# A change to a kernel

A Trainium2 kernel in raw Bass. Each change is traced through the code before it is run; then its result is given, and at the end why.

## The inputs

From the reference program:

~~~python
D_MODEL = 1024
BATCH = 1
SEQ = 512
DEPTH = 1
GLA_HEADS = 4
GLA_QK = D_MODEL // 2
GLA_V = D_MODEL
GLA_DK = GLA_QK // GLA_HEADS
GLA_DV = GLA_V // GLA_HEADS
GLA_LOWRANK = 16
GLA_LOGIT_NORM = 16.0
HGRN_EXPAND = 128
HGRN_HEADS = D_MODEL // HGRN_EXPAND
HGRN_K = D_MODEL
HGRN_V = D_MODEL
HGRN_DV = HGRN_V // HGRN_HEADS
D_FF = ((8 * D_MODEL // 3 + 255) // 256) * 256
CONV_W = 3
CHUNK = 64
EPS = 1e-6
IN_SIZES = (GLA_QK, GLA_QK, GLA_V, GLA_V, GLA_LOWRANK,
            HGRN_K, HGRN_K, HGRN_V, HGRN_V, D_MODEL, D_MODEL)
D_IN = sum(IN_SIZES)
kernel_name = "hybrid_gla_hgrn2_convffn_adaln"
_drawn_inputs = setup_inputs
def setup_inputs(seed: int = 0) -> dict:
    key = jax.random.key(seed)
    ks = jax.random.split(key, 20)
    def nrm(k, shape, scale):
        return jax.random.normal(k, shape, jnp.float32) * scale
    return {
        "x": nrm(ks[0], (BATCH, SEQ, D_MODEL), 1.0),
        "c": nrm(ks[1], (BATCH, D_MODEL), 1.0),
        "w_ada": nrm(ks[2], (DEPTH, D_MODEL, 6 * D_MODEL), 0.5 * D_MODEL ** -0.5),
        "b_ada": nrm(ks[3], (DEPTH, 6 * D_MODEL), 0.02),
        "norm_mix_w": 1.0 + nrm(ks[4], (DEPTH, D_MODEL), 0.02),
        "w_in": nrm(ks[5], (DEPTH, D_MODEL, D_IN), D_MODEL ** -0.5),
        "w_gk2": nrm(ks[6], (DEPTH, GLA_LOWRANK, GLA_QK), GLA_LOWRANK ** -0.5),
        "b_gk2": nrm(ks[7], (DEPTH, GLA_QK), 0.1),
        "gla_norm_w": 1.0 + nrm(ks[8], (DEPTH, GLA_DV), 0.02),
        "hgrn_lb": nrm(ks[9], (DEPTH + 1, HGRN_K), 0.1),
        "hgrn_norm_w": 1.0 + nrm(ks[10], (DEPTH, HGRN_DV), 0.02),
        "w_out": nrm(ks[11], (DEPTH, D_MODEL, D_MODEL), D_MODEL ** -0.5),
        "norm_ffn_w": 1.0 + nrm(ks[12], (DEPTH, D_MODEL), 0.02),
        "w_up": nrm(ks[13], (DEPTH, D_MODEL, 2 * D_FF), D_MODEL ** -0.5),
        "conv_w": nrm(ks[14], (DEPTH, CONV_W, 2 * D_FF), CONV_W ** -0.5),
        "conv_b": nrm(ks[15], (DEPTH, 2 * D_FF), 0.02),
        "w_down": nrm(ks[16], (DEPTH, D_FF, D_MODEL), D_FF ** -0.5),
        "final_norm_w": 1.0 + nrm(ks[17], (D_MODEL,), 0.02),
    }
def setup_inputs(seed=0):
    import zlib
    import numpy as np
    out = dict(_drawn_inputs(seed))
    spreads = {}
    factors = {'b_ada': 2.736,
     'norm_mix_w': 8.0,
     'w_gk2': 2.728,
     'b_gk2': 8.0,
     'gla_norm_w': 27.145,
     'hgrn_lb': 8.0,
     'hgrn_norm_w': 22.985,
     'norm_ffn_w': 22.748,
     'conv_b': 21.99,
     'final_norm_w': 8.503}
    for name, (base, spread) in spreads.items():
        noise = np.random.default_rng([zlib.crc32(name.encode()), seed]).standard_normal(out[name].shape)
        drawn = base * np.exp(spread * noise) if base else spread * noise
        out[name] = __import__('jax').numpy.asarray(drawn.astype(out[name].dtype))
    for name, factor in factors.items():
        out[name] = (out[name] * factor).astype(out[name].dtype)
    return out
~~~

## The kernel

This version passes the check below. Parts that the changes do not touch are left out, as marked.

~~~python
from contextlib import ExitStack
import concourse.bass as bass
from concourse import mybir
F32 = mybir.dt.float32
F32R = mybir.dt.float32r
BF16 = mybir.dt.bfloat16
U32 = mybir.dt.uint32
ALU = mybir.AluOpType
ACT = mybir.ActivationFunctionType
P = 128
D = 1024
T = 512
KT = D // P
TT = T // P
CHUNK = 64
NCH = T // CHUNK
# ... lines 17 to 38 left out
U_DOWN = U_UP + 2 * FT
U_END = U_DOWN + FT
RING, RAW = 6, 3
AHEAD = 4
LAST = 18
S_A, S_HQ, S_B = 8, 12, 14
N_ACT, N_DVE = 16, 10
B_PROJ, B_MISC, B_STATE, B_O = 0, 2, 4, 6
V_BANKS = (0, 1, 4, 5)
OUT_BANKS = (0, 1, 4, 5)
TAKE_AFTER = (0, 1, 3, 5)
MISC_Z = 2
# ... lines 51 to 57 stand in the diff
V_TAP0, V_TAP1, V_TAP2 = 128, 172, 256
PIECES = KT // 2
SUMS_AFTER = {(0, 0): 1, (1, 2): 2, (3, 2): 3}
TURN_AFTER = {(0, 1): 1, (1, 3): 2, (3, 3): 3}
def slot(u):
    return u % RING
def raw_slot(u):
    return (u - AHEAD) % RAW
def raw_count(u):
    return (u - AHEAD) // RAW + 1
def act_count(n):
    return n + 1 if n < S_HQ else n - 1
# ... lines 70 to 89 left out
def build(nc, x, c, w_ada, b_ada, norm_mix_w, w_in, w_gk2, b_gk2, gla_norm_w, hgrn_lb, hgrn_norm_w,
          w_out, norm_ffn_w, w_up, conv_w, conv_b, w_down, final_norm_w, out):
    ctx = ExitStack()
    with ctx:
        def sem(name):
            return ctx.enter_context(nc.semaphore(name))
# ... lines 96 to 101 left out
        w_hi = sb("w_hi", [P, RING, KT, P], F32R)
        w_lo = sb("w_lo", [P, RING, KT, P], F32R)
        h_hi = sb("h_hi", [P, KT, T], F32R)
        h_lo = sb("h_lo", [P, KT, T], F32R)
        vecs = sb("vecs", [P, 3 * P])
        ada = sb("ada", [P, 48])
        ident = sb("ident", [P, P])
        ones = sb("ones", [P, P])
        cols = sb("cols", [P, 64])
        eps_c, one_c = cols[:, 0:1], cols[:, 1:2]
        c_act = cols[:, 2:10]
        a_mix = cols[:, 10:18]
# ... lines 114 to 120 stand in the diff
        lrT = sb("lrT", [P, T])
        gk2 = sb("gk2", [P, T])
        gk2_g = sb("gk2_g", [P, P])
        scan_mask = sb("scan_mask", [P, T], BF16)
        causal = sb("causal", [P, P])
        init = ExitStack()
        si = sbuf(init)
        xT = si("xT", [P, KT, T])
        rows = si("rows", [P, 3, P])
        c_row = si("c_row", [KT, P])
        c_rep = si("c_rep", [P, KT, 32])
# ... lines 132 to 141 left out
        sm = sbuf(mix)
        merged = sm("merged", [P, KT, T])
        ada_w = sm("ada_w", [P, 2, D])
        ada_acc = sm("ada_acc", [P, D])
        v = sm("v", [P, TT, 4 * P])
        qs = sm("qs", [P, 2, T])
        ks = sm("ks", [P, 2, T])
        qe = sm("qe", [P, 2, T])
        kp = sm("kp", [P, 2, T])
        bcum = sm("bcum", [P, 2, T])
        d_ref = sm("d_ref", [P, 2, T])
        d_last = sm("d_last", [P, 2, T])
        lg = sm("lg", [P, 2, T])
# ... lines 155 to 163 stand in the diff
        rms = sm("rms", [P, 3 * TT])
        rn = sm("rn", [P, 3 * TT])
        gnw_b = sm("gnw_b", [P, 2 * P])
        hnw_b = sm("hnw_b", [P, P])
        mix.close()
        sf = sbuf(ctx)
        prod = sf("prod", [P, FT, T])
        hres = sf("hres", [P, KT, T])
        hres_tok = sf("hres_tok", [P, TT, D])
        conv = sf("conv", [P, 6, T])
        n_tmp = sf("n_tmp", [P, 2, T])
# ... lines 175 to 181 left out
        ps = ctx.enter_context(nc.psum_tensor("ps", [P, 8, T], F32))
# ... lines 183 to 198 left out
        mask_made = sem("mask_made")
# ... lines 200 to 227 left out
        taken_act = sem("taken_act")
        taken_dve = sem("taken_dve")
        ada_used = sem("ada_used")
        ada_made = sem("ada_made")
        gk2_made = sem("gk2_made")
        z_done = sem("z_done")
        z_made = sem("z_made")
        soft_step = sem("soft_step")
        ln_made = sem("ln_made")
        sig_made = sem("sig_made")
        la_made = sem("la_made")
# ... lines 239 to 244 stand in the diff
        kT_made = sem("kT_made")
        scored = sem("scored")
        sT_made = sem("sT_made")
        u_done = sem("u_done")
        state_made = sem("state_made")
        o_done = sem("o_done")
        sq_made = sem("sq_made")
        rn_made = sem("rn_made")
        nw_in = sem("nw_in")
        nw_made = sem("nw_made")
        sides_made = sem("sides_made")
        gated = sem("gated")
        rms_made = sem("rms_made")
        y_made = sem("y_made")
# ... lines 259 to 288 left out
        fin_weighed = sem("fin_weighed")
        fin_made = sem("fin_made")
        fin_last_act = sem("fin_last_act")
        fin_last_dve = sem("fin_last_dve")
        def unit_view(w):
            return w[0].rearrange("(k p) c -> p k c", p=P)
        win_v, wout_v, wup_v, wada_v = map(unit_view, (w_in, w_out, w_up, w_ada))
        wdown_v = w_down[0].rearrange("(f p) n -> f p n", p=P)
        def prod_wait(eng, g, n):
            m, gg = (n - 2, g) if n >= 2 else (n - 2 + NU, g - 1)
            if m < S_A:
# ... lines 300 to 308 stand in the diff
            sp.dma_start(c_row[:], c[0].rearrange("(r p) -> r p", p=P)).then_inc(c_in, 16)
            for t in range(TT):
                sp.dma_start(x_tok[:, t], x[0, t * P:(t + 1) * P, :]).then_inc(x_in[t], 16)
            for i in range(PIECES):
                if i >= 2:
                    sp.wait_ge(ada0_summed, i - 1)
                for a in range(2):
                    c0 = a * D + 2 * i * P
                    sp.dma_start(ada_w0[:, i % 2, :, a], wada_v[:, :, c0:c0 + 2 * P]).then_inc(ada0_in[i], 16)
                for a in range(2):
                    c0 = VALUES[2 * a][0]
# ... lines 320 to 326 left out
            def ada_loads(g, ms):
                for m in ms:
# ... lines 329 to 332 left out
                    sp.dma_start(ada_w[:, m % 2], wada_v[:, m, bass.ds(g * D + 2 * D, D)]
                                 ).then_inc(ada_in[m % 2], 16)
            def group_loads(g, first):
                for n in range(NU):
# ... lines 337 to 339 left out
                    if first and n == S_A:
                        sp.dma_start(gnw_b[:], gla_norm_w.to_broadcast([P, 2 * P])).then_inc(nw_in, 16)
                        sp.dma_start(hnw_b[:], hgrn_norm_w.to_broadcast([P, P])).then_inc(nw_in, 16)
                    if not (first and n < AHEAD):
                        load(u, win_v[:, :, bass.ds(g * step + c0, P)],
# ... lines 345 to 354 left out
            for j in range(KT):
                load(U_OUT + j, wout_v[:, :, j * P:(j + 1) * P], U_OUT + j - RAW + 1)
                if j == 5:
# ... lines 358 to 362 left out
                    sp.dma_start(fw_b[:], final_norm_w.rearrange("(a d) -> a d", a=1).to_broadcast([P, D])
                                 ).then_inc(fw_in, 16)
                if j == 7:
                    sp.wait_ge(gf_saved, 16)
                    sp.dma_start(gf_b[:], gf_dram.rearrange("(a d) -> a d", a=1).to_broadcast([P, D])
                                 ).then_inc(gf_in, 16)
            with sp.Fori(0, 7) as r:
                for m in range(6):
                    u = U_UP + m
                    load(u, wup_v[:, :, bass.ds(r * 3 * P + (m // 2) * P + (m % 2) * D_FF, P)],
# ... lines 373 to 376 left out
            with sp.Fori(0, 3) as r:
                for m in range(6):
                    u = U_DOWN + m
                    load(u, wdown_v[bass.ds(r * 6 + m, 1)].rearrange("a p n -> (a p) n"), r * 6 + u - RAW + 1)
# ... lines 381 to 386 left out
            for half, made in ((1, fin_last_dve), (0, fin_last_act)):
                sp.wait_ge(made, 1)
                d = slice(half * T, (half + 1) * T)
                sp.dma_start(out[0, (TT - 1) * P:T, d], prod[:, 4 + 2 * (TT - 1) + half]).then_inc(out_done, 16)
            sp.wait_ge(out_done, 16 * (TT + 1))
        @block.gpsimd
        def _(pool):
# ... lines 394 to 397 left out
                               pattern=[[-1, P]], channel_multiplier=1).then_inc(const_made, 1)
            pool.memset(w_lr[:], 0.0).then_inc(w_lr_zero, 1)
            pool.memset(gk2[:], 0.0).then_inc(gk2_zero, 1)
            pool.wait_ge(w_lr_zero, 1)
            pool.dma_start(w_lr[:, :, 0:LOWRANK], win_v[:, :, GLR:GLR + LOWRANK]).then_inc(w_lr_in, 16)
            pool.wait_ge(gk2_zero, 1)
            for j in range(4):
                pool.dma_start(gk2[32 * j:32 * j + LOWRANK, :], w_gk2[0]).then_inc(gk2_in, 16)
            pool.memset(scan_mask[:], 1.0).then_inc(mask_made, 1)
            pool.memset(causal[:], 1.0).then_inc(mask_made, 1)
            pool.wait_ge(mask_made, 2)
# ... lines 409 to 416 stand in the diff
                s = h % 2
# ... lines 418 to 423 stand in the diff
                pool.wait_ge(taken_act, g * N_ACT + act_count(n))
                pool.tensor_tensor(sg[:, j % 2, 0:2 * P], sg[:, j % 2, 0:2 * P], sg[:, j % 2, 2 * P:T], ALU.mult
                                   ).then_inc(sides_made, 1)
                pool.wait_ge(taken_dve, g * N_DVE + dve_count(n))
                pool.wait_ge(sides_made, g * 2 * TT + j + 1)
                pool.tensor_tensor(gate[:, j], gate[:, j], sg[:, j % 2, 0:2 * P], ALU.mult).then_inc(gated, 1)
            def both(g, t):
                pool.wait_ge(y_made, g * 3 * TT + TT + 2 * t + 2)
                pool.tensor_tensor(gate[:, t], gate[:, t], gate[:, TT + t], ALU.add).then_inc(summed, 1)
            def group(g, first):
                pool.wait_ge(taken_act, g * N_ACT + act_count(4 if first else 0))
# ... lines 435 to 450 left out
            with pool.Fori(0, 7) as r:
                for q in range(3):
                    pool.wait_ge(gate_made, r * 3 + q + 1)
                    pool.wait_ge(conv_made, r * 6 + 2 * q + 2)
                    pool.tensor_tensor(prod[:, bass.ds(r * 3 + q, 1), :].rearrange("p a t -> p (a t)"),
                                       conv[:, 2 * q], conv[:, 2 * q + 1], ALU.mult).then_inc(prod_made, 1)
            pool.wait_ge(gate_made, 22)
            pool.wait_ge(conv_made, 44)
            pool.tensor_tensor(prod[:, 21], conv[:, 0], conv[:, 1], ALU.mult).then_inc(prod_made, 1)
        @block.scalar
        def _(act):
# ... lines 462 to 473 left out
            def row(dst, src, n):
                act.dma_start(rows[dst % P:dst % P + n, dst // P, :], src).then_inc(rows_in, 16)
# ... lines 476 to 484 left out
            act.activation(cols[:, 62:63], one_c, ACT.Sigmoid).then_inc(start_act, 1)
            act.wait_ge(c_turned, 1)
            act.activation(c_act, ps[:, 1, 0:KT], ACT.Sigmoid).then_inc(start_act, 1)
            act.activation(cols[:, 61:62], one_c, ACT.Sqrt).then_inc(start_act, 1)
# ... lines 489 to 529 left out
            def exps(g, h, inv):
                s = h % 2
                act.wait_ge(d_made, g * 6 + 2 * h + 2)
                if h == 2:
                    act.wait_ge(o_done, g * 3 + 1)
                else:
                    act.wait_ge(o_done, g * 3)
                act.activation(kp[:, s], d_last[:, s], ACT.Exp, scale=-inv).then_inc(exp_made, 1)
                act.activation(decay[:, h], bcum[:, s, CHUNK - 1::CHUNK], ACT.Exp, scale=inv).then_inc(exp_made, 1)
                act.activation(ks[:, s], d_ref[:, s], ACT.Exp, scale=-inv).then_inc(exp_made, 1)
                act.activation(qs[:, s], d_ref[:, s], ACT.Exp, scale=inv).then_inc(exp_made, 1)
                act.activation(qe[:, s], bcum[:, s], ACT.Exp, scale=inv).then_inc(exp_made, 1)
# ... lines 542 to 548 left out
            def take_kT(g, h):
                act.wait_ge(turned, g * 3 + h + 1)
                act.wait_ge(u_done, g * 3 + (1 if h == 2 else 0))
                act.activation(kT[:, h % 2].rearrange("p t c -> p (t c)"), ps[:, MISC_T[h]], ACT.Copy
                               ).then_inc(kT_made, 1)
            def gla_rms(g):
                act.wait_ge(o_done, g * 3 + 1)
# ... lines 556 to 561 left out
            def hgrn_rms(g):
                for i in range(2 * TT):
                    w, t = i // TT, i % TT
                    if t == 0:
                        act.wait_ge(o_done, g * 3 + 2 + w)
# ... lines 567 to 570 left out
                act.activation(cols[:, 62:63], one_c, ACT.Sigmoid)
            def root(g, i, a, b, dv):
                act.wait_ge(sq_made, g * 12 + b)
                act.wait_ge(y_made, g * 12)
                act.activation(rn[:, a:b], rms[:, a:b], ACT.Ln, bias=eps_c, scale=SCALE2 / dv).then_inc(rms_made, 1)
                act.wait_ge(rms_made, g * 2 + i + 1)
                act.activation(rn[:, a:b], rn[:, a:b], ACT.Exp, scale=-0.5).then_inc(rn_made, 1)
            def take_merged(g):
                act.wait_ge(xT_out, 16)
                act.wait_ge(mt_done, g * TT + TT)
                for i in range(2):
                    act.activation(merged[:, bass.ds(g * 2 + i, 1), :].rearrange("p a t -> p (a t)"),
                                   ps[:, B_STATE + i], ACT.Copy).then_inc(merged_made, 1)
# ... lines 584 to 591 left out
            def group(g, first, last):
                v0 = 0 if first else 2
                q0 = 4 if first else 0
                for n in range(NU):
# ... lines 596 to 599 left out
                    if n == 8:
                        for i in range(2):
                            act.wait_ge(sig_made, g * 4 + i + 1)
                            act.activation(lg[:, i], lg[:, i], ACT.Ln, bias=lb[:, bass.ds(g * 2 + i, 1)],
                                           scale=omlb[:, bass.ds(g * 2 + i, 1)]).then_inc(ln_made, 1)
# ... lines 605 to 626 left out
                    elif n == q0:
                        act.wait_ge(qq_made, g * 6)
                        act.activation(qry[:, 1], bank, ACT.Copy).then_inc(taken_act, 1)
                    elif n == q0 + 1:
                        act.wait_ge(kk_made, g * 6)
                        act.activation(key[:, 1], bank, ACT.Copy).then_inc(taken_act, 1)
                    elif n in (6, 7):
# ... lines 634 to 637 left out
                        else:
                            act.wait_ge(kk_made, g * 6 + 2)
                        act.activation(lg[:, i], bank, ACT.Sigmoid).then_inc(sig_made, 1)
                        act.activation(key[:, i], bank, ACT.Sigmoid, scale=-1.0).then_inc(taken_act, 1)
                    elif S_HQ <= n < S_B:
                        act.wait_ge(qq_made, g * 6 + 2)
# ... lines 644 to 661 left out
            for k in (6, 7):
                act.activation(h_hi[:, k], ps[:, B_STATE + k - 6], ACT.Copy).then_inc(m_hi_made, 1)
            split_hi(U_OUT + 4, 16 * raw_count(U_OUT + 4), U_OUT)
            split_hi(U_OUT + 5, 16 * raw_count(U_OUT + 5), U_OUT)
            act.activation(cols[:, 62:63], one_c, ACT.Ln).then_inc(start_act, 1)
# ... lines 667 to 685 left out
            def conv_unit(r, m):
# ... lines 687 to 691 left out
                act.activation(conv[:, m], ps[:, m], ACT.Identity, bias=vecs[:, bass.ds(ch + V_CONVB, 1)],
                               scale=vecs[:, bass.ds(ch + V_TAP2, 1)]).then_inc(conv_a, 1)
# ... lines 694 to 706 left out
            def prod_hi(r, f, free, dst=None):
                act.wait_ge(prod_made, r * 6 + f + 1)
                act.wait_ge(proj_done, free)
                act.activation(dst if dst is not None else h_hi[:, f % 6], prod[:, bass.ds(r * 6 + f, 1), :].rearrange("p a t -> p (a t)"),
# ... lines 711 to 730 left out
            act.activation(cols[:, 62:63], one_c, ACT.Sqrt).then_inc(start_act, 1)
            for t in range(TT):
                for half in range(2):
                    act.wait_ge(fin_step, 4 * t + 2 * half + 2)
                    act.activation(prod[:, half], hres_tok[:, t, half * T:(half + 1) * T], ACT.Square,
                                   accum_out=fss[:, 2 * t + half:2 * t + half + 1]).then_inc(fsq_made, 1)
# ... lines 737 to 749 left out
        def _(dve):
# ... lines 751 to 757 left out
            dve.memset(cols[:, 0:1], EPS).then_inc(cols_made, 1)
            dve.memset(cols[:, 1:2], 1.0).then_inc(cols_made, 1)
            dve.memset(qscale, float(SCALE2) ** 0.5).then_inc(cols_made, 1)
            dve.wait_ge(start_act, 2)
            dve.tensor_tensor(c_act, ps[:, 1, 0:KT], c_act, ALU.mult).then_inc(start_dve, 1)
            dve.wait_ge(start_dve, 1)
            dve.tensor_copy(c_rep[:], c_act.unsqueeze(2).to_broadcast([P, KT, 32])).then_inc(c_rep_made, 1)
            def ada0_finish(i):
# ... lines 766 to 773 left out
                dve.scalar_tensor_tensor(out=a_mix[:, k0:k0 + 2], in0=ada[:, 8 + k0:10 + k0], scalar=1.0,
                                         in1=vecs[:, V_NMIX + k0:V_NMIX + k0 + 2],
                                         op0=ALU.add, op1=ALU.mult).then_inc(ada0_made, 1)
                dve.wait_ge(ada0_made, 2 * i + 2)
            def x_scaled(k):
# ... lines 779 to 781 left out
                dve.scalar_tensor_tensor(out=xs[:, k % 2], in0=xT[:, k], scalar=a_mix[:, k:k + 1], in1=rb[:],
                                         op0=ALU.mult, op1=ALU.mult).then_inc(xs_made, 1)
# ... lines 784 to 793 left out
            for t in range(TT):
                if t == TT - 1:
                    dve.wait_ge(start_act, 7)
                    dve.tensor_scalar(rst, ssq, 1.0 / D, EPS, ALU.mult, ALU.add).then_inc(start_dve, 1)
# ... lines 798 to 803 left out
            for t in range(TT):
                dve.tensor_scalar(h_full[:, 7, t * P:(t + 1) * P], ident[:], rst[:, t:t + 1], None,
                                  ALU.mult).then_inc(rdiag_made, 1)
# ... lines 807 to 836 left out
            dve.tensor_tensor(lb, lbt[:, 1], lbt[:, 4], ALU.mult).then_inc(start_dve, 1)
            dve.wait_ge(start_dve, 9)
            dve.tensor_scalar(omlb, lb, -1.0, 1.0, ALU.mult, ALU.add).then_inc(start_dve, 1)
            dve.wait_ge(gk2_in, 4 * 16)
            def decays(g, h, b):
                b3 = bcum[:, b].rearrange("p (c t) -> p c t", t=CHUNK)
                if h:
                    dve.wait_ge(ln_made, g * 2 + h)
                dve.wait_ge(exp_made, g * 15 + (0, 0, 5)[h])
                src = lg[:, max(h - 1, 0)]
                dve.tensor_tensor_scan(bcum[:, b], scan_mask[:], src, 0.0, ALU.mult, ALU.add).then_inc(scan_made, 1)
                dve.wait_ge(scan_made, g * 3 + h + 1)
                for dst, at in ((d_last, CHUNK - 1), (d_ref, CHUNK // 2 - 1)):
                    dve.tensor_tensor(dst[:, b].rearrange("p (c t) -> p c t", t=CHUNK), b3,
                                      b3[:, :, at:at + 1].to_broadcast([P, NCH, CHUNK]),
# ... lines 852 to 866 stand in the diff
                dve.wait_ge(sT_made, g * 3 + h)
                dve.memset(cols[:, 63:64], 0.0)
                dve.copy_predicated(sT[:, h % 2], causal[:].bitcast(U32).unsqueeze(1).to_broadcast([P, TT, P]),
                                    ps[:, MISC_S[h]].rearrange("p (t i) -> p t i", i=P)).then_inc(sT_made, 1)
            def states(g, w):
# ... lines 872 to 887 stand in the diff
                dve.wait_ge(sig_made, g * 4 + 2 + i + 1)
                dve.tensor_tensor(qry[:, i], ps[:, B_PROJ + (U_MIX + S_HQ + i) % 2], qry[:, i], ALU.mult
                                  ).then_inc(taken_dve, 1)
            def weigh(g, n):
                dve.wait_ge(taken_act, g * N_ACT + act_count(n))
                bank = ps[:, B_PROJ + (U_MIX + n) % 2, 0:2 * P]
                if n < S_HQ:
                    dve.wait_ge(mt_done, g * TT)
                    ins = dve.tensor_tensor(gate[:, n - S_A], bank, gnw_b[:], ALU.mult)
                else:
                    dve.wait_ge(summed, g * TT)
                    ins = dve.tensor_tensor(gate[:, TT + n - S_B].rearrange("p (a b) -> p a b", b=P),
                                            bank.rearrange("p (a b) -> p a b", b=P),
                                            hnw_b[:].unsqueeze(1).to_broadcast([P, 2, P]), ALU.mult)
                ins.then_inc(taken_dve, 1)
            def gla_y(g, t):
                dve.wait_ge(rn_made, g * 2 + 1)
                dve.wait_ge(gated, g * 2 * TT + t + 1)
                dve.scalar_tensor_tensor(out=gate[:, t], in0=ps[:, B_O + t // 2, (t % 2) * 2 * P:(t % 2 + 1) * 2 * P],
                                         scalar=rn[:, t:t + 1], in1=gate[:, t], op0=ALU.mult, op1=ALU.mult
                                         ).then_inc(y_made, 1)
            def hgrn_y(g, t):
                dve.wait_ge(rn_made, g * 2 + 2)
                dve.wait_ge(gated, g * 2 * TT + TT + t + 1)
                for w in range(2):
                    i = TT * (w + 1) + t
                    part = gate[:, TT + t, w * P:(w + 1) * P]
                    dve.scalar_tensor_tensor(out=part, in0=ps[:, O_B[t], w * P:(w + 1) * P], scalar=rn[:, i:i + 1],
                                             in1=part, op0=ALU.mult, op1=ALU.mult).then_inc(y_made, 1)
            def ada_rows(g, m):
                dve.wait_ge(ada_in[m % 2], (g * 4 + m // 2 + 1) * 16)
                if m == 0:
                    dve.wait_ge(ada_summed, g)
                    ins = dve.tensor_scalar(ada_acc[:], ada_w[:, 0], c_act[:, 0:1], None, ALU.mult)
                else:
                    dve.wait_ge(ada_used, g * KT + m)
                    ins = dve.scalar_tensor_tensor(out=ada_acc[:], in0=ada_w[:, m % 2], scalar=c_act[:, m:m + 1],
                                                   in1=ada_acc[:], op0=ALU.mult, op1=ALU.add)
                ins.then_inc(ada_used, 1)
            def gla_z(g):
                dve.wait_ge(z_done, g + 1)
                dve.tensor_scalar(lg[:, 0], ps[:, MISC_Z], vecs[:, bass.ds(g + V_BGK, 1)], None, ALU.add
                                  ).then_inc(z_made, 1)
            def gla_decays(g):
                dve.wait_ge(soft_step, g * 3 + 3)
                dve.scalar_tensor_tensor(out=lg[:, 0], in0=lg[:, 0], scalar=0.0, in1=lg[:, 1],
                                         op0=ALU.min, op1=ALU.subtract).then_inc(la_made, 1)
                dve.wait_ge(la_made, g + 1)
                decays(g, 0, 0)
            def merged_lo_late(a, b, count):
                dve.wait_ge(m_hi_made, count)
                dve.tensor_tensor(h_lo[:, a:b, EARLY:T], merged[:, a:b, EARLY:T],
                                  h_hi[:, a:b, EARLY:T].bitcast(F32), ALU.subtract).then_inc(m_lo_made, 1)
            def group(g, first, last):
                if not first:
# ... lines 943 to 949 stand in the diff
                    if n == (4 if first else 3):
# ... lines 951 to 958 stand in the diff
                    for m in (HI_AT_FIRST if first else HI_AT).get(n, ()):
                        split_lo(U_MIX + m, g * NU + U_MIX + m + 1)
                        if m == 2 and not first:
                            hgrn_y(g - 1, TT - 1)
                    if first and n == 7:
                        dve.wait_ge(nw_in, 32)
                        for w_b in (gnw_b, hnw_b):
                            dve.tensor_scalar(w_b[:], w_b[:], qscale, None, ALU.mult).then_inc(nw_made, 1)
                        dve.wait_ge(nw_made, 2)
                    if n == (6 if first else 5):
                        dve.wait_ge(taken_act, g * N_ACT + act_count(5 if first else 1))
                        times_k(g, 0)
                    if n == 8:
                        mask_scores(g, 0)
                    if n == 9:
                        decays(g, 1, 1)
                    if n == 10:
                        decays(g, 2, 0)
                    if n == 11:
# ... lines 978 to 983 stand in the diff
                    rows_at = ADA_ROWS_FIRST if first else ADA_ROWS
                    if n in rows_at:
                        ada_rows(g, rows_at.index(n))
                    if n == 17:
                        dve.wait_ge(ada_summed, g + 1)
                        dve.tensor_tensor(ada[:, bass.ds(g * 8 + 16, 8)], ps[:, B_STATE + 1, 3 * P:3 * P + 8],
                                          vecs[:, bass.ds(g * 8 + V_BADA + 16, 8)], ALU.add).then_inc(ada_made, 1)
                    if last and n == NU - 1:
                        for k in range(6):
                            dve.wait_ge(m_hi_made, k + 1)
                            dve.tensor_tensor(h_lo[:, k, 0:EARLY], merged[:, k, 0:EARLY],
# ... lines 995 to 1011 left out
            for k in (6, 7):
                dve.wait_ge(m_hi_made, k + 3)
                dve.tensor_tensor(h_lo[:, k], ps[:, B_STATE + k - 6], h_hi[:, k].bitcast(F32), ALU.subtract
# ... lines 1015 to 1018 left out
            dve.scalar_tensor_tensor(out=a_ffn, in0=ada[:, 32:40], scalar=1.0, in1=vecs[:, V_NFFN:V_NFFN + 8],
                                     op0=ALU.add, op1=ALU.mult).then_inc(a_ffn_made, 1)
# ... lines 1021 to 1025 left out
            for j in range(KT):
                dve.wait_ge(proj_done, U_OUT + max(j, 1) + 1)
                dve.scalar_tensor_tensor(out=hres[:, j], in0=ps[:, OUT_BANKS[j % 4]],
                                         scalar=ada[:, 16 + j:17 + j], in1=hres[:, j],
                                         op0=ALU.mult, op1=ALU.add).then_inc(hres_made, 1)
# ... lines 1031 to 1038 left out
            def n_scaled(k):
                if k >= 2:
                    dve.wait_ge(n_lo_made, k - 1)
                dve.tensor_tensor(n_tmp[:, k % 2], prod[:, KT + k], rn2[:], ALU.mult).then_inc(n_made, 1)
# ... lines 1043 to 1054 left out
            def taps(r, m, b, end):
                ch = r * 3 + (m // 2) + (m % 2) * FT if end is None else end + (m % 2) * FT
                dve.wait_ge(conv_a, r * 6 + b + 1)
                dve.scalar_tensor_tensor(out=conv[:, m, 1:T], in0=ps[:, m, 0:T - 1],
                                         scalar=vecs[:, bass.ds(ch + V_TAP1, 1)], in1=conv[:, m, 1:T],
                                         op0=ALU.mult, op1=ALU.add).then_inc(conv_b_, 1)
                dve.wait_ge(conv_b_, r * 6 + b + 1)
                dve.scalar_tensor_tensor(out=conv[:, m, 2:T], in0=ps[:, m, 0:T - 2],
                                         scalar=vecs[:, bass.ds(ch + V_TAP0, 1)], in1=conv[:, m, 2:T],
                                         op0=ALU.mult, op1=ALU.add).then_inc(conv_made, 1)
# ... lines 1065 to 1073 left out
            def prod_lo(r, f, lo=None, hi=None):
# ... lines 1075 to 1077 left out
                dve.tensor_tensor(lo, prod[:, bass.ds(r * 6 + f, 1), :].rearrange("p a t -> p (a t)"),
# ... lines 1079 to 1095 left out
            for t in range(TT):
                for half in range(2):
                    d = slice(half * T, (half + 1) * T)
                    y = prod[:, 2 + half]
                    i = 4 * t + 2 * half
                    dve.wait_ge(y_done, 2 * t + half + 1)
                    dve.tensor_tensor(y, ps[:, 2 * t + half], gf_b[:, d], ALU.mult).then_inc(fin_step, 1)
# ... lines 1103 to 1105 left out
                    dve.tensor_tensor(prod[:, 4 + 2 * t + half], hres_tok[:, t, d], fw_b[:, d], ALU.mult
# ... lines 1107 to 1114 left out
            dve.tensor_scalar(prod[:, 5 + 2 * t], prod[:, 5 + 2 * t], frs[:, t:t + 1], None, ALU.mult
                              ).then_inc(fin_last_dve, 1)
        @block.tensor
        def _(pe):
            def three(dst, pairs, start=True, stop=True):
                n = len(pairs)
                for i, ((a_hi, a_lo), (b_hi, b_lo)) in enumerate(pairs):
                    pe.matmul(dst, a_hi, b_hi, start=start and i == 0, stop=False)
                    pe.matmul(dst, a_hi, b_lo, start=False, stop=False)
                    last = pe.matmul(dst, a_lo, b_hi, start=False, stop=stop and i == n - 1)
# ... lines 1125 to 1132 left out
            for t in range(TT):
                pe.wait_ge(x_in[t], 16)
                for half in range(2):
                    if t >= 2:
                        pe.wait_ge(xT_made_dve if half else xT_made_act, t - 1)
                    for k in range(4):
                        j = 4 * half + k
                        last = pe.transpose(ps[:, 2 + (2 * t + half) % 4, k * P:(k + 1) * P],
# ... lines 1141 to 1167 left out
            def low_rank_part(half):
                for k in range(4 * half, 4 * half + 4):
                    pe.wait_ge(h_full_made, k + 1)
                    j = 32 * (k % 4)
                    last = pe.matmul(ps[j:j + 32, B_MISC], w_lr[:, k], h_full[:, k], start=half == 0, stop=half == 1)
# ... lines 1173 to 1176 left out
            for k in range(KT):
                pe.wait_ge(lo_made, k // 2 + 1)
                pe.wait_ge(h_lo_made, k + 1)
                for t in range(TT):
# ... lines 1181 to 1183 left out
                    tok = slice(t * P, (t + 1) * P)
                    last = three(ps[:, V_BANKS[t]].rearrange("p (a b) -> p a b", b=P),
                                 [((h_hi[:, k, tok], h_lo[:, k, tok]), (w_hi[:, 0:4, k], w_lo[:, 0:4, k]))],
                                 start=k == 0, stop=k == KT - 1)
                    if k == KT - 1:
                        last.then_inc(proj_done, 1)
                    if (k, t) in SUMS_AFTER:
                        ada0_sums(SUMS_AFTER[k, t])
                    if (k, t) in TURN_AFTER:
                        ada0_turn(TURN_AFTER[k, t])
            def turn(g, h):
                pe.wait_ge(kk_made, g * 6 + 2 * h + 1)
                for t in range(TT):
                    last = pe.transpose(ps[:, MISC_T[h], t * P:(t + 1) * P], kp[:, h % 2, t * P:(t + 1) * P], ident[:])
# ... lines 1198 to 1257 stand in the diff
                    for i in range(2):
                        last = pe.transpose(ps[:, B_STATE + i, t * P:(t + 1) * P], gate[:, t, i * P:(i + 1) * P], ident[:])
                    last.then_inc(mt_done, 1)
            def low_rank(g):
                pe.wait_ge(gk2_made, g + 1)
                pe.wait_ge(lr_taken, 1)
                pe.wait_ge(sT_made, g * 3)
                pe.wait_ge(y_made, g * 12)
                pe.matmul(ps[:, MISC_Z], gk2_g[:], lrT[:], start=True, stop=True).then_inc(z_done, 1)
            def group(g, first):
                quads = (S_A, S_B) if first else (2, S_A, S_B)
                for n in range(NU):
# ... lines 1270 to 1284 left out
                    if quad:
                        tok = slice((n - quad[0]) * P, (n - quad[0] + 1) * P)
                        last = three(ps[:, bank].rearrange("p (a b) -> p a b", b=P),
                                     [((h_hi[:, k, tok], h_lo[:, k, tok]), (w_hi[:, 2:6, k], w_lo[:, 2:6, k]))
                                      for k in range(KT)])
                    else:
                        last = unit(u, bank)
                    last.then_inc(proj_done, 1)
                    if n == 1 and not first:
                        low_rank(g)
                        merged_turn(g - 1)
                    if n == 7:
                        pe.wait_ge(z_made, g + 1)
# ... lines 1298 to 1304 stand in the diff
                        pe.wait_ge(kT_made, g * 3 + 1)
# ... lines 1306 to 1315 stand in the diff
                        score(g, 2)
                    if n == 15:
# ... lines 1318 to 1324 stand in the diff
                        last.then_inc(ada_summed, 1)
            group(0, True)
            with pe.Fori(1, GROUPS) as g:
                group(g, False)
            def interleaved(u0, banks, ready, counts, between):
                pe.wait_ge(lo_made, u0 + len(banks))
                for k in range(KT):
                    if k in (2, 4):
                        between(k)
                    pe.wait_ge(ready, counts[k])
                    for i, bank in enumerate(banks):
# ... lines 1336 to 1348 left out
            def token_major(t):
                if t == 0:
                    pe.wait_ge(y_made, 12 * GROUPS)
# ... lines 1352 to 1381 left out
            def down(a_hi, a_lo, u, t, half, start=False, stop=False):
                s = slot(u)
                tok = slice(t * P, (t + 1) * P)
                cols_ = slice(4 * half, 4 * half + 4)
                return three(ps[:, 2 * t + half].rearrange("p (a b) -> p a b", b=P),
# ... lines 1387 to 1392 left out
            for t in (3, 1, 2, 0):
                if t == 0:
                    pe.wait_ge(conv_made, 2 * FT)
                for half in range(2):
                    last = down(p0_hi, p0_lo, U_DOWN, t, half, start=True)
            last.then_inc(proj_done, 1)
            def down_unit(r, m):
                pe.wait_ge(lo_made, r * 6 + U_DOWN + m + 1)
                pe.wait_ge(p_lo_made, r * 6 + m + 1)
                for t in range(TT):
                    for half in range(2):
                        last = down(h_hi[:, m % 6], h_lo[:, m % 6], U_DOWN + m, t, half)
# ... lines 1405 to 1412 left out
            for t in range(TT):
                for half in range(2):
                    for f in range(LAST, FT):
                        last = down(h_hi[:, f % 6], h_lo[:, f % 6], U_DOWN + f, t, half, stop=f == FT - 1)
# ... lines 1417 to 1419 left out
def kernel(**inputs):
# ... lines 1421 to 1425 left out
    for name in _INS:
        a = np.ascontiguousarray(inputs[name])
        arrays[f"in_{name}_dram"] = a
        args.append(nc.dram_tensor(f"in_{name}_dram", a.shape, mybir.dt.from_np(a.dtype), kind="ExternalInput").ap())
# ... lines 1430 to 1433 left out
~~~

## The check

Each version is built for the chip and then run in the instruction-level simulator with its race detector on. The run must end, and the outputs must be finite and agree with the reference within bounds. A version can fail by a data race, a semaphore race, a deadlock, NaN or inf, wrong values, a read of memory that it has not written, or a refusal by the build. The simulator fills memory that was never written with NaN and refuses most reads of bytes that still belong to an earlier tile.

## Change 1, to the kernel above

~~~diff
--- before.py
+++ after.py
@@ -51,7 +51,7 @@
 MISC_T = (2, 2, 3)
 MISC_S = (3, 3, 2)
 O_B = (6, 7, 2, 3)
-GROUP_STATES = 3 * 7
+GROUP_STATES = 3 * (TT - 1)
 EARLY = 3 * P
 M_LO = (7, 7, 8, 8, 8, 8, 9, 10)
 V_BADA, V_NMIX, V_NFFN, V_CONVB, V_LB, V_BGK = 0, 48, 56, 64, 108, 124
@@ -114,7 +114,8 @@
         lb, omlb = cols[:, 18:26], cols[:, 26:34]
         a_ffn = cols[:, 34:42]
         ssq, rst = cols[:, 45:49], cols[:, 49:53]
-        qscale = cols[:, 53:54]
+        decay2 = cols[:, 42:54].rearrange("p (h t) -> p h t", t=TT)
+        qscale = cols[:, 58:59]
         frs = cols[:, 54:58]
         fss = sb("fss", [P, 2 * TT])
         lbt = sb("lbt", [P, 5, KT])
@@ -155,9 +156,11 @@
         key = sm("key", [P, 2, T])
         qry = sm("qry", [P, 2, T])
         decay = sm("decay", [P, 3, NCH])
+        kx = sm("kx", [P, 2, TT, CHUNK])
+        qx = sm("qx", [P, 2, TT, CHUNK])
         kT = sm("kT", [P, 2, TT, P])
         sT = sm("sT", [P, 2, TT, P])
-        state = sm("state", [P, NCH - 1, 2 * P])
+        state = sm("state", [P, TT - 1, 2 * P])
         gate = sm("gate", [P, 2 * TT, 2 * P])
         sg = sm("sg", [P, 2, T])
         squares = sm("squares", [P, T])
@@ -239,6 +242,8 @@
         scan_made = sem("scan_made")
         d_made = sem("d_made")
         exp_made = sem("exp_made")
+        kd_made = sem("kd_made")
+        qd_made = sem("qd_made")
         kk_made = sem("kk_made")
         qq_made = sem("qq_made")
         turned = sem("turned")
@@ -300,9 +305,14 @@
                 eng.wait_ge(taken_act, gg * N_ACT + act_count(m))
             else:
                 eng.wait_ge(taken_dve, gg * N_DVE + dve_count(m))
-        def gla_u(i):
-            a = ((i // 2) % 2) * 2 * P
-            return ps[:, B_STATE + i % 2 + 2 * (i // 4), a:a + 2 * P]
+        def u_of(w, t):
+            if w == 0:
+                return ps[:, B_STATE + t // 2, (t % 2) * 2 * P:(t % 2 + 1) * 2 * P]
+            return ps[:, B_STATE + w - 1, t * P:(t + 1) * P]
+        def by_chunk(ap, odd):
+            return ap.rearrange("p (t c i) -> p t c i", c=2, i=CHUNK)[:, :, odd]
+        def one_per_chunk(h, odd):
+            return decay[:, h].rearrange("p (t c) -> p t c", c=2)[:, :, odd:odd + 1].to_broadcast([P, TT, CHUNK])
         block = ctx.enter_context(nc.Block())
         @block.sync
         def _(sp):
@@ -409,8 +419,6 @@
             pool.memset(scan_mask[:].rearrange("p (c t) -> p c t", t=CHUNK)[:, :, 0:1], 0.0).then_inc(mask_made, 1)
             pool.affine_select(out=causal[:], in_=causal[:], compare_op=ALU.is_ge, fill=0.0, base=0,
                                pattern=[[1, P]], channel_multiplier=-1).then_inc(mask_made, 1)
-            pool.wait_ge(mask_made, 4)
-            pool.memset(causal[0:CHUNK, CHUNK:P], 0.0).then_inc(mask_made, 1)
             pool.wait_ge(proj_done, 1)
             pool.memset(sT[:], 0.0).then_inc(mask_made, 1)
             def times_q(g, h, q):
@@ -418,6 +426,10 @@
                 pool.wait_ge(exp_made, g * 15 + 5 * h + 4)
                 pool.tensor_tensor(qs[:, s], qs[:, s], q, ALU.mult).then_inc(qq_made, 1)
                 pool.wait_ge(exp_made, g * 15 + 5 * h + 5)
+                pool.tensor_tensor(qx[:, s], by_chunk(qe[:, s], 1), by_chunk(q, 1), ALU.mult).then_inc(qd_made, 1)
+                pool.tensor_tensor(by_chunk(qe[:, s], 1), by_chunk(qe[:, s], 1), one_per_chunk(h, 0), ALU.mult
+                                   ).then_inc(qd_made, 1)
+                pool.wait_ge(qd_made, g * 6 + 2 * h + 2)
                 pool.tensor_tensor(qe[:, s], qe[:, s], q, ALU.mult).then_inc(qq_made, 1)
             def gate_mul(g, j):
                 n = S_A + j if j < TT else S_B + j - TT
@@ -852,15 +864,26 @@
                                       ALU.subtract).then_inc(d_made, 1)
             def times_k(g, h):
                 s = h % 2
-                for i, e in enumerate((kp, ks)):
-                    dve.wait_ge(exp_made, g * 15 + 5 * h + (1, 3)[i])
+                def with_key(dst, e, view):
                     if h == 0:
-                        ins = dve.tensor_tensor(e[:, s], e[:, s], key[:, 1], ALU.mult)
-                    else:
-                        ins = dve.scalar_tensor_tensor(out=e[:, s], in0=key[:, h - 1],
-                                                       scalar=omlb[:, bass.ds(g * 2 + (h - 1), 1)], in1=e[:, s],
-                                                       op0=ALU.mult, op1=ALU.mult)
-                    ins.then_inc(kk_made, 1)
+                        return dve.tensor_tensor(dst, e, view(key[:, 1]), ALU.mult)
+                    return dve.scalar_tensor_tensor(out=dst, in0=view(key[:, h - 1]),
+                                                    scalar=omlb[:, bass.ds(g * 2 + (h - 1), 1)], in1=e,
+                                                    op0=ALU.mult, op1=ALU.mult)
+                def first_half(ap):
+                    return by_chunk(ap, 0)
+                def whole(ap):
+                    return ap
+                dve.wait_ge(exp_made, g * 15 + 5 * h + 2)
+                d = decay[:, h].rearrange("p (t c) -> p t c", c=2)
+                with_key(kx[:, s], first_half(kp[:, s]), first_half).then_inc(kd_made, 1)
+                dve.tensor_tensor(decay2[:, h], d[:, :, 0], d[:, :, 1], ALU.mult).then_inc(kd_made, 1)
+                dve.tensor_tensor(first_half(kp[:, s]), first_half(kp[:, s]), one_per_chunk(h, 1), ALU.mult
+                                  ).then_inc(kd_made, 1)
+                dve.wait_ge(kd_made, g * 9 + 3 * h + 3)
+                with_key(kp[:, s], kp[:, s], whole).then_inc(kk_made, 1)
+                dve.wait_ge(exp_made, g * 15 + 5 * h + 3)
+                with_key(ks[:, s], ks[:, s], whole).then_inc(kk_made, 1)
             def mask_scores(g, h):
                 dve.wait_ge(scored, g * 3 + h + 1)
                 dve.wait_ge(o_done, g * 3 + (1 if h == 2 else 0))
@@ -872,16 +895,14 @@
                 dve.wait_ge(o_done, g * 3 + (1 if w else 0))
                 dv = 2 * P if w == 0 else P
                 side = slice((w == 2) * P, (w == 2) * P + dv)
-                for i in range(NCH - 1):
-                    if i == 0:
+                for t in range(TT - 1):
+                    if t == 0:
                         dve.wait_ge(u_done, g * 3 + w + 1)
-                    u = gla_u(i) if w == 0 else ps[:, B_STATE + i % 2, (i // 2) * P:(i // 2 + 1) * P]
-                    if i == 0:
-                        ins = dve.tensor_copy(state[:, 0, side], u)
+                        ins = dve.tensor_copy(state[:, 0, side], u_of(w, 0))
                     else:
-                        dve.wait_ge(state_made, g * GROUP_STATES + 7 * w + i)
-                        ins = dve.scalar_tensor_tensor(out=state[:, i, side], in0=state[:, i - 1, side],
-                                                       scalar=decay[:, w, i:i + 1], in1=u,
+                        dve.wait_ge(state_made, g * GROUP_STATES + (TT - 1) * w + t)
+                        ins = dve.scalar_tensor_tensor(out=state[:, t, side], in0=state[:, t - 1, side],
+                                                       scalar=decay2[:, w, t:t + 1], in1=u_of(w, t),
                                                        op0=ALU.mult, op1=ALU.add)
                     ins.then_inc(state_made, 1)
             def silu(g, i):
@@ -943,7 +964,7 @@
                     dve.wait_ge(z_done, g)
                 dve.tensor_copy(gk2_g[:], gk2[:, bass.ds(g * P, P)]).then_inc(gk2_made, 1)
                 if first:
-                    dve.wait_ge(mask_made, 6)
+                    dve.wait_ge(mask_made, 5)
                 for n in range(NU):
                     if n == (4 if first else 2):
                         gla_z(g)
@@ -951,8 +972,6 @@
                         gla_decays(g)
                     if n == 9:
                         states(g, 0)
-                    if n == 13:
-                        states(g, 1)
                     if n == 15:
                         mask_scores(g, 1)
                         mask_scores(g, 2)
@@ -978,6 +997,7 @@
                         times_k(g, 1)
                         times_k(g, 2)
                     if n == 14:
+                        states(g, 1)
                         states(g, 2)
                         for t in range(TT):
                             gla_y(g, t)
@@ -1198,60 +1218,48 @@
                 last.then_inc(turned, 1)
             def score(g, h):
                 pe.wait_ge(kk_made, g * 6 + 2 * h + 2)
-                pe.wait_ge(qq_made, g * 6 + 2 * h + 1)
+                pe.wait_ge(qq_made, g * 6 + 2 * h + 2)
                 half = CHUNK // 2
                 for t in range(TT):
                     for j in range(0, P, half):
                         i = slice(t * P + j, t * P + (j // CHUNK + 1) * CHUNK)
                         last = pe.matmul(ps[j:j + half, MISC_S[h], i], ks[:, h % 2, t * P + j:t * P + j + half],
                                          qs[:, h % 2, i], start=True, stop=True)
+                    for j in range(0, CHUNK, half):
+                        last = pe.matmul(ps[j:j + half, MISC_S[h], t * P + CHUNK:(t + 1) * P],
+                                         kx[:, h % 2, t, j:j + half], qx[:, h % 2, t], start=True, stop=True)
                 last.then_inc(scored, 1)
-            def chunk_states(g, w):
-                pe.wait_ge(kT_made, g * 3 + w + 1)
-                if w == 0:
+            def tile_states(g, ws):
+                pe.wait_ge(kT_made, g * 3 + ws[-1] + 1)
+                pe.wait_ge(state_made, g * GROUP_STATES + (TT - 1) * ws[0])
+                if ws[0] == 0:
                     pe.wait_ge(merged_made, g * 2)
-                    pe.wait_ge(y_made, g * 12)
-                pe.wait_ge(state_made, g * GROUP_STATES + 7 * w)
-                for i in range(NCH - 1):
-                    rows_ = slice(CHUNK * (i % 2), CHUNK * (i % 2) + CHUNK)
-                    if w == 0:
-                        u, dv = gla_u(i), slice(0, 2 * P)
-                    else:
-                        u, dv = ps[:, B_STATE + i % 2, (i // 2) * P:(i // 2 + 1) * P], slice((w + 1) * P, (w + 2) * P)
-                    last = pe.matmul(u, kT[rows_, w % 2, i // 2], v[rows_, i // 2, dv], start=True, stop=True)
-                last.then_inc(u_done, 1)
+                for w in ws:
+                    dv = slice(0, 2 * P) if w == 0 else slice((w + 1) * P, (w + 2) * P)
+                    for t in range(TT - 1):
+                        last = pe.matmul(u_of(w, t), kT[:, w % 2, t], v[:, t, dv], start=True, stop=True)
+                    last.then_inc(u_done, 1)
             def outputs(g, hs):
                 h = hs[-1]
                 pe.wait_ge(sT_made, g * 3 + h + 1)
                 pe.wait_ge(qq_made, g * 6 + 2 * h + 2)
-                pe.wait_ge(state_made, g * GROUP_STATES + 7 * (h + 1))
-                pe.wait_ge(y_made, g * 12 + (TT if hs[0] else 0))
-                rounds = [[(0, 0), (0, 2)], [(0, 1), (0, 3)]] if hs[0] == 0 else [[(h, t) for t in range(TT)] for h in (1, 2)]
-                for pairs in rounds:
-                    parts = []
-                    for h, t in pairs:
+                pe.wait_ge(state_made, g * GROUP_STATES + (TT - 1) * (h + 1))
+                pe.wait_ge(y_made, g * 12 + (TT if h else 0))
+                for h in hs:
+                    for t in range(TT):
                         if h == 0:
                             o = ps[:, B_O + t // 2, (t % 2) * 2 * P:(t % 2 + 1) * 2 * P]
                             dv, side = slice(0, 2 * P), slice(0, 2 * P)
                         else:
                             o = ps[:, O_B[t], (h - 1) * P:h * P]
                             dv, side = slice((h + 1) * P, (h + 2) * P), slice((h - 1) * P, h * P)
-                        if t == 0:
-                            for a in (0, CHUNK):
-                                pe.matmul(o[a:a + CHUNK], sT[:, h % 2, 0, a:a + CHUNK], v[:, 0, dv],
-                                          start=True, stop=a == 0)
-                        else:
-                            pe.matmul(o, sT[:, h % 2, t], v[:, t, dv], start=True, stop=False)
-                        parts.append((h, t, o, side))
-                    for h, t, o, side in parts:
-                        for i in (2 * t, 2 * t + 1):
-                            if i:
-                                last = pe.matmul(o[(i % 2) * CHUNK:(i % 2 + 1) * CHUNK],
-                                                 qe[:, h % 2, i * CHUNK:(i + 1) * CHUNK],
-                                                 state[:, i - 1, side], start=False, stop=True)
-                last.then_inc(o_done, len(hs))
+                        last = pe.matmul(o, sT[:, h % 2, t], v[:, t, dv], start=True, stop=t == 0)
+                        if t:
+                            last = pe.matmul(o, qe[:, h % 2, t * P:(t + 1) * P], state[:, t - 1, side],
+                                             start=False, stop=True)
+                    last.then_inc(o_done, 1)
             def merged_turn(g):
-                pe.wait_ge(state_made, g * GROUP_STATES + 21)
+                pe.wait_ge(state_made, (g + 1) * GROUP_STATES)
                 pe.wait_ge(ada_made, g + 1)
                 for t in range(TT):
                     pe.wait_ge(summed, g * TT + t + 1)
@@ -1298,7 +1306,7 @@
                         turn(g, 0)
                         score(g, 0)
                     if n == 8:
-                        chunk_states(g, 0)
+                        tile_states(g, (0,))
                     if n == 10:
                         outputs(g, (0,))
                     if n == 11:
@@ -1306,10 +1314,8 @@
                         turn(g, 1)
                         pe.wait_ge(sT_made, g * 3 + 1)
                         turn(g, 2)
-                    if n == 12:
-                        chunk_states(g, 1)
                     if n == 13:
-                        chunk_states(g, 2)
+                        tile_states(g, (1, 2))
                     if n == 14:
                         pe.wait_ge(kT_made, g * 3 + 3)
                         score(g, 1)
@@ -1318,7 +1324,7 @@
                         outputs(g, (1, 2))
                     if n == 16:
                         pe.wait_ge(ada_used, g * KT + KT)
-                        pe.wait_ge(state_made, g * GROUP_STATES + 21)
+                        pe.wait_ge(state_made, (g + 1) * GROUP_STATES)
                         for m in range(KT):
                             last = pe.matmul(ps[:, B_STATE + 1, 3 * P + m:3 * P + m + 1], ada_acc[:, m * P:(m + 1) * P],
                                              ones[:, 0:1], start=True, stop=True)
~~~

### Trace

1. Hunks in order.
   - `GROUP_STATES` goes from 21 to 9.
   - `decay2` takes `cols[:, 42:54]`, over `ssq` 45:49 and `rst` 49:53. `qscale` moves to column 58.
   - `kx` and `qx` are added, and `state` shrinks from 7 slots to 3.
   - Semaphores `kd_made` and `qd_made` are added.
   - `gla_u` becomes `u_of`, with two chunk views.
   - Pool: the `causal` corner memset and its wait go. `times_q` gains two multiplies.
   - DVE: `times_k` is rewritten, `states` makes 3 steps, the `mask_made` wait becomes 5, and `states(g, 1)` moves to n == 14.
   - PE: `score` gains cross blocks, `tile_states` replaces `chunk_states`, and `outputs` is rewritten with a new place for the `o_done` increment. Calls move to n == 13.

2. Space. `kx` and `qx` take 2·4·64·4 = 2048 bytes each, 4096 together. `state` goes from 7·1024 to 3·1024 bytes, which is 4096 less. `gate` and later tensors keep their addresses; only `kT`, `sT` and the start of `state` shift by 4096. The `sT` memset still follows `proj_done` 1, and `kx` is first written inside group 0. Layout pressure is unchanged.

3. Columns. `decay2` needs 3·4 = 12 columns, and 42:54 has 12. `a_ffn` ends at 42, `frs` is 54:58, and the scratch columns shown are 61 to 63, so `qscale` at 58 meets no printed name. `rst` feeds `rdiag_made` on DVE ahead of the groups, and `decay2` is written by DVE later. Any later use of `ssq` lies in lines not printed.

4. `mask_made`. The increments are the `scan_mask` memset, the `causal` memset, the strided zero, `affine_select` and the `sT` memset: five, and DVE waits for 5, the full count. The removed wait for 4 protected only the removed memset. The mask now keeps column ≥ row, including rows 0–63 by columns 64–127, which `score` must therefore write.

5. `score`. For j = 0 and 32 the new matmuls write `ps[j:j+32, bank, t*P+64:(t+1)*P]`, so that block is covered for all four t. Values: `kx` is key times `kp`, the decay to the end of chunk 0; `qx` is query times `qe`, the decay from the start of chunk 1. Their product is the right cross-chunk factor.

6. `times_k` counts. ACT increments `exp_made` in the order `kp`, `decay`, `ks`, `qs`, `qe`. The wait for `5 * h + 2` covers `kp` and `decay`. Three `kd_made` per head make nine per group; for g = 0, h = 2 the wait is 9 and for g = 1, h = 0 it is 12, each the exact total. Does the in-place multiply of `kp` disturb the read by `kx`? Both run on the VectorE queue, `kx` first, with no wait between them. `kx` slot 0 is reused by h = 2 only after `exp_made` 12, which follows ACT's `o_done` wait of `g * 3 + 1`, after `score(g, 0)`. That closes the reuse of `kx`.

7. `times_q`. `qx` reads the odd chunks of `qe`, and the next instruction rewrites them. `qd_made` is 2 per head, 6 per group; h = 1 waits 4 and h = 2 waits 6. The final multiply reads after that wait. `score` now waits for `qq_made` 2h + 2, which follows `qx`. The same function supplies both counts with only an `exp_made` wait between, and `exps` has no wait between its five, so no cycle arises.

8. `tile_states`. For w = 0, tiles 0 and 1 go to bank 4 and tile 2 to bank 5. The removed `y_made` wait protected the old use of banks 6 and 7; `merged_made` still protects 4 and 5. For (1, 2) the wait `state_made` ≥ 9g + 3 means all reads of w = 0 are done. `u_done` rises after w = 1 in bank 4, and PE then writes w = 2 in bank 5 while DVE reads bank 4: different banks. The increment per w is harmless here.

9. `states`. For w = 1, t = 1 waits 9g + 4 and t = 2 waits 9g + 5. The recurrence uses `decay2` = product of both chunk decays, and `kp` of the first half carries the second chunk's decay, so values agree. `outputs` waits 9g + 3 and 9g + 9; these totals are exact. DVE's `states(g, 1)` at n == 14 needs only PE's n == 13 work.

10. `outputs`, accumulation. Within a bank each tile's start matmul is followed at once by its accumulating one, or for t = 0 is itself the stop, so no later start clears an open group. For h = 0 banks 6 and 7 are used; for h = 1 and 2 the banks are `O_B` = 6, 7, 2, 3, columns 0:128 and 128:256.

11. `outputs`, completion. Before, `last.then_inc(o_done, len(hs))` came once after every matmul of both heads, so for (1, 2) the count went from 3g + 1 to 3g + 3 at the end. Now `last.then_inc(o_done, 1)` stands inside `for h in hs`. With g = 0 the count becomes 2 when h = 1 finishes, and PE goes on with h = 2 in banks 6, 7, 2, 3 at columns 128:256. Who waits for 2? ACT's `hgrn_rms`: `act.wait_ge(o_done, g * 3 + 2 + w)`, with w = 0 giving exactly 2.

12. Does anything hold ACT's reads of w = 0 until h = 2 is written? The body at 567 to 570 is left out; by its role it reads head w's outputs, in `O_B[t]`, columns w·P, as `hgrn_y` does. `outputs` has no wait between its heads, so PE does not wait for ACT either. PE's h = 2, t = 0 write to bank 6 and ACT's w = 0, t = 0 read of bank 6 start from the same event. The Trainium skill's PSUM page states that TensorE writing and ScalarE reading one bank and quadrant collide even at disjoint columns, and that the hardware does not arbitrate. The kernel elsewhere orders even reads: `weigh` and `silu` wait for ACT before reading the same bank.

13. Is the other early increment harmful? For hs = (0,) there is one head, so the count of 3g + 1 is unchanged. `states(g, 1)` waits for 3g + 1 only. Only the 3g + 2 wait changes meaning.

14. Weighing. The arithmetic, counts, space and deadlock checks close. The remaining fault is the early `o_done`, which leaves ScalarE's reads of the first HGRN head unordered against TensorE's writes of the second in banks 6, 7, 2 and 3, first in group 0. The forecast is a PSUM bank conflict reported as a data race; the unprinted body of `hgrn_rms` is the main uncertainty.

Verdict before the run: it fails with a data race (chance of passing: 13 in 100).

### Result

The version failed with a data race.

~~~text
PsumBankConflict: PSUM bank conflict (core 0): Activation READ(ps) and the earlier PE WRITE(ps) both use PSUM bank 6, partitions 0-31, and nothing orders them: the earlier instruction is PE instruction #673 and engine Activation is only synchronized with PE instructions through #672.
Prior Instruction I-4330 :  PE Matmult out=[dt.float32@ps_set+3200:[[4096, 128], [1, 128]]] in=[dt.float32@v_set+384:[[2048, 128], [1, 128]], dt.float32@sT_set:[[1024, 128], [1, 128]]] start_tensor_calc=True stop_tensor_calc=True tile_size=(128, 128) tile_position=(0, 0) 
Current Instruction I-1069 : ACT Activation wait:S[sq_made]>=4 out=[dt.float32@squares_set:[[512, 128], [1, 128]], dt.float32@rms_set+4:[[12, 128], [1, 1]]] in=[dt.float32@ps_set+3072:[[4096, 128], [1, 128]], 0, 1, 0] func=ActivationFunctionType.Square  update:S[sq_made]++1
~~~

## Trying a fix

Steps 11 and 12 found it: PE #673 writes h = 2, t = 0 at `ps_set+3200`, while Activation reads w = 0, t = 0 at +3072, synchronized through #672, the last h = 1 matmul. The repair must signal both heads after the loop.

~~~diff
--- before.py
+++ after.py
@@ -1258,5 +1258,5 @@
                             last = pe.matmul(o, qe[:, h % 2, t * P:(t + 1) * P], state[:, t - 1, side],
                                              start=False, stop=True)
-                    last.then_inc(o_done, 1)
+                last.then_inc(o_done, len(hs))
             def merged_turn(g):
                 pe.wait_ge(state_made, (g + 1) * GROUP_STATES)
~~~

The last h = 2 matmul now raises `o_done` from 3g + 1 to 3g + 3, so ScalarE's wait for 3g + 2 covers every write to banks 6, 7, 2 and 3. A single head still adds one, and group totals stay three. The similar `u_done` increment separates bank 4 from bank 5 and can stay. No new cycle appears; remaining risks are values and later groups, which the first run did not reach. Chance of passing: 88 in 100.

The patched version passed the check.

The run confirms that one increment after both heads closes the race, and the check found no fault behind it; no chip ran the patched version. The patch cures the fault. It gives up only an overlap of the first head's squares with the second head's matmuls. "The repair must signal both heads after the loop" is too strong: making the wait in `hgrn_rms` ask for `g * 3 + 3` for both heads would also order them (not run).

## Why change 1 failed

The deciding rule is in the message and on the Trainium skill's PSUM page: engines conflict by bank and 32-partition quadrant. A TensorE write overlapping a ScalarE read there raises `PSUM_COLLISION`, even at disjoint columns, and the read mostly returns wrong data. A chip can therefore be harmed if the two overlap (not run).

Before the change, `last.then_inc(o_done, len(hs))` stood after all the rounds, so the count rose only when both heads were finished.

The trace in hindsight. The forecast before the first run was right. Step 11 decided it, and step 12 named the pair in the message. Step 12 took ScalarE's read by its role, since the body of `hgrn_rms` is left out; the message confirms it.

One phrase of step 9 leaves out a wait: "needs only PE's n == 13 work". `states(g, 1)` also waits `o_done` at 3g + 1, raised by `outputs(g, (0,))` at n == 10, which PE issues before n == 13. Step 7's "with only an `exp_made` wait between" is false too: `pool.wait_ge(qd_made, g * 6 + 2 * h + 2)` also stands between the two `qq_made` increments. Pool raises that count itself just before, so the finding of no cycle stands.

Steps 4, 6, 7 and 9 hold in their counts: 5 `mask_made`, and per group 9 `kd_made`, 6 `qd_made` and 9 `state_made`. The patched version keeps the rest of the change and passed, so under the simulator the column overlay, the moved waits and the cross blocks stand together; no run tested one of them alone.

To carry over. When a semaphore increment moves from after a loop into it, find each wait on the intermediate counts and check whether the rest of the loop still touches what the waiter then uses. Between two compute engines that goes by bytes in SBUF; in PSUM it goes by bank and 32-partition quadrant, whatever the columns.
